# A change to a kernel

A Trainium2 kernel in Tile. Each change is traced through the code before it is run; then its result is given, and at the end why.

## The inputs

From the reference program:

~~~python
D_MODEL = 1024
BATCH = 1
SEQ = 512
DEPTH = 1
SSM_WIDTH = D_MODEL // 2
SSM_GROUP = 16
SSM_GROUPS = SSM_WIDTH // SSM_GROUP
SSM_STATE = 64
DT_MIN = 1e-3
DT_MAX = 1e-1
ATTN_HEADS = 8
ATTN_KV_HEADS = 2
HEAD_DIM = 64
ATTN_WIDTH = ATTN_HEADS * HEAD_DIM
IDX_HEADS = 8
IDX_DIM = 32
TOPK_MAX = 256
Q_BLOCK = 128
ROPE_THETA = 10000.0
NEG_BIG = -1e30
PEER_HEADS = 8
PEER_KEYS = 128
PEER_EXPERTS = PEER_KEYS * PEER_KEYS
PEER_KEY_DIM = 128
PEER_TOPK = 16
PEER_CHUNK = 128
NORM_EPS = 1e-6
IN_SPLITS = (SSM_WIDTH, ATTN_WIDTH, ATTN_KV_HEADS * HEAD_DIM, ATTN_KV_HEADS * HEAD_DIM,
             IDX_HEADS * IDX_DIM, IDX_DIM, IDX_HEADS, D_MODEL, D_MODEL)
IN_WIDTH = sum(IN_SPLITS)
kernel_name = "hybrid_s5_dsa_peer_block"
_drawn_inputs = setup_inputs
def setup_inputs(seed: int = 0) -> dict:
    key = jax.random.key(seed)
    ks = jax.random.split(key, 24)
    f32 = jnp.float32
    L, D, G, P, N = DEPTH, D_MODEL, SSM_GROUPS, SSM_STATE, SSM_GROUP
    nrm = lambda k, shape, s: jax.random.normal(k, shape, f32) * s
    x = jax.random.normal(ks[0], (BATCH, SEQ, D), f32)
    norm1_g = 1.0 + nrm(ks[1], (L, D), 0.02)
    w_in = nrm(ks[2], (L, D, IN_WIDTH), D ** -0.5)
    a_re = -0.5 * (1.0 + nrm(ks[3], (L, G, P), 0.01))
    a_im = jnp.broadcast_to(math.pi * jnp.arange(P, dtype=f32), (L, G, P)) + nrm(ks[4], (L, G, P), 0.01)
    log_dt = jax.random.uniform(ks[5], (L, G), f32, math.log(DT_MIN), math.log(DT_MAX))
    b_re = nrm(ks[6], (L, G, P, N), (2.0 * N) ** -0.5)
    b_im = nrm(ks[7], (L, G, P, N), (2.0 * N) ** -0.5)
    c_re = nrm(ks[8], (L, G, N, P), P ** -0.5)
    c_im = nrm(ks[9], (L, G, N, P), P ** -0.5)
    d_skip = nrm(ks[10], (L, SSM_WIDTH), 1.0)
    w_glu = nrm(ks[11], (L, SSM_WIDTH, SSM_WIDTH), SSM_WIDTH ** -0.5)
    w_ssm_up = nrm(ks[12], (L, SSM_WIDTH, D), SSM_WIDTH ** -0.5)
    w_attn_up = nrm(ks[13], (L, ATTN_WIDTH, D), ATTN_WIDTH ** -0.5)
    w_out = nrm(ks[14], (L, D, D), D ** -0.5)
    norm2_g = 1.0 + nrm(ks[15], (L, D), 0.02)
    peer_wq = nrm(ks[16], (L, D, PEER_HEADS * 2 * PEER_KEY_DIM), D ** -0.5)
    peer_k1 = nrm(ks[17], (L, PEER_HEADS, PEER_KEYS, PEER_KEY_DIM), PEER_KEY_DIM ** -0.5)
    peer_k2 = nrm(ks[18], (L, PEER_HEADS, PEER_KEYS, PEER_KEY_DIM), PEER_KEY_DIM ** -0.5)
    peer_u = nrm(ks[19], (L, PEER_EXPERTS, D), D ** -0.5)
    peer_v = nrm(ks[20], (L, PEER_EXPERTS, D), PEER_HEADS ** -0.5)
    norm_f_g = 1.0 + nrm(ks[21], (D,), 0.02)
    return {"x": x, "norm1_g": norm1_g, "w_in": w_in, "a_re": a_re, "a_im": a_im,
            "log_dt": log_dt, "b_re": b_re, "b_im": b_im, "c_re": c_re, "c_im": c_im,
            "d_skip": d_skip, "w_glu": w_glu, "w_ssm_up": w_ssm_up, "w_attn_up": w_attn_up,
            "w_out": w_out, "norm2_g": norm2_g, "peer_wq": peer_wq, "peer_k1": peer_k1,
            "peer_k2": peer_k2, "peer_u": peer_u, "peer_v": peer_v, "norm_f_g": norm_f_g}
def setup_inputs(seed=0):
    import zlib
    import numpy as np
    out = dict(_drawn_inputs(seed))
    spreads = {}
    factors = {'a_re': 200.0,
     'norm_f_g': 20.652,
     'a_im': 28.52,
     'log_dt': 30.248,
     'b_re': 33.376,
     'b_im': 34.304,
     'c_re': 33.48,
     'c_im': 34.928}
    for name, (base, spread) in spreads.items():
        noise = np.random.default_rng([zlib.crc32(name.encode()), seed]).standard_normal(out[name].shape)
        drawn = base * np.exp(spread * noise) if base else spread * noise
        out[name] = __import__('jax').numpy.asarray(drawn.astype(out[name].dtype))
    for name, factor in factors.items():
        out[name] = (out[name] * factor).astype(out[name].dtype)
    return out
~~~

## The kernel

This version passes the check below. Parts that the changes do not touch are left out, as marked.

~~~python
import math
from contextlib import ExitStack
import numpy as np
import concourse.bass as bass
import concourse.tile as tile
from concourse import mybir
from concourse._compat import with_exitstack
from concourse.masks import make_identity
F32 = mybir.dt.float32
F32R = mybir.dt.float32r
F16 = mybir.dt.float16
U32 = mybir.dt.uint32
I32 = mybir.dt.int32
AF = mybir.ActivationFunctionType
ALU = mybir.AluOpType
AX = mybir.AxisListType
PSUM = bass.MemoryType.PSUM
DRAM = bass.MemoryType.DRAM
T = 512
D = 1024
P = 128
NT = T // P
NKD = D // P
HEADS = 8
KEYS = 128
TOPK = 16
IDX_KEEP = 128
EPS = 1e-6
BIG = 1e30
GONE = -3e38
GSC = 2.0 ** 14
ROW_LEN = [16 // (a + 1) for a in range(16)]
ROW_START = [sum(ROW_LEN[:a]) for a in range(16)]
NCAND = sum(ROW_LEN)
TC = 16
NBLK = 9
EPB = 4
NHOLD = 36
STEP = 5.2
@with_exitstack
def block_kernel(ctx, tc, I, out, dbg=None):
    nc = tc.nc
    V, S, G, PE = nc.vector, nc.scalar, nc.gpsimd, nc.tensor
    dma = nc.sync.dma_start
    def dump(name, ap):
        if dbg is not None and name in dbg:
            dma(dbg[name], ap)
    const = ctx.enter_context(tc.tile_pool(name="const", bufs=1))
    dram = ctx.enter_context(tc.tile_pool(name="dram", bufs=1, space=DRAM))
    ident = const.tile([P, P], F32, name="ident")
    make_identity(nc, ident)
    h_d = dram.tile([NT, P, D], F32, name="h_d")
    g_d = dram.tile([(T - P) // TC, P, KEYS * TC], F32, name="g_d")
    hn0_d = dram.tile([P, D], F32, name="hn0_d")
    def split(H, L, src, e=V):
        S.copy(H, src)
        e.tensor_tensor(L, src, H.bitcast(F32), op=ALU.subtract)
    def mm3(ps, parts):
        n = len(parts)
        for i, (wh, wl, xh, xl) in enumerate(parts):
            PE.matmul(ps, wh, xh, start=(i == 0), stop=False)
            PE.matmul(ps, wh, xl, start=False, stop=False)
            PE.matmul(ps, wl, xh, start=False, stop=(i == n - 1))
    def inv_rms(pool, ss, tag):
        ms = pool.tile([P, 1], F32, name="ms", tag=tag + "ms")
        rt = pool.tile([P, 1], F32, name="rt", tag=tag + "rt")
        r = pool.tile([P, 1], F32, name="r", tag=tag + "r")
        V.tensor_scalar(ms, ss, 1.0 / D, EPS, op0=ALU.mult, op1=ALU.add)
        S.activation(rt, ms, AF.Sqrt)
        V.reciprocal(r, rt)
        V.tensor_tensor(rt, r, r, op=ALU.mult)
        V.tensor_tensor(rt, rt, ms, op=ALU.mult)
        V.tensor_scalar(rt, rt, -0.5, 1.5, op0=ALU.mult, op1=ALU.add)
        V.tensor_tensor(r, r, rt, op=ALU.mult)
        return r
    def norm_to(pool, xin, grow, outt, tag):
        ss = pool.tile([P, 1], F32, name="ss", tag=tag + "ss")
        S.activation(outt, xin, AF.Square, accum_out=ss)
        r = inv_rms(pool, ss, tag)
        V.scalar_tensor_tensor(outt, xin, r, grow, op0=ALU.mult, op1=ALU.mult)
    wts = ctx.enter_context(tc.tile_pool(name="wts", bufs=3))
    hn_stack = ctx.enter_context(ExitStack())
    hnp = hn_stack.enter_context(tc.tile_pool(name="hnp", bufs=1))
    sig_d = dram.tile([16, P, T], F32, name="sig_d")
    def tt(o, a, b, op, e=V):
        e.tensor_tensor(o, a, b, op=op)
        return o
    def cmul(orr, oi, ar, ai, br, bi, t1, t2, e=V):
        tt(t1, ar, br, ALU.mult, e)
        tt(t2, ai, bi, ALU.mult, e)
        tt(orr, t1, t2, ALU.subtract, e)
        tt(t1, ar, bi, ALU.mult, e)
        tt(t2, ai, br, ALU.mult, e)
        tt(oi, t1, t2, ALU.add, e)
    with ExitStack() as fr:
        wk = fr.enter_context(tc.tile_pool(name="wk", bufs=2))
        psm = fr.enter_context(tc.tile_pool(name="psm", bufs=5, space=PSUM))
        pst = fr.enter_context(tc.tile_pool(name="pst", bufs=2, space=PSUM))
        pso = fr.enter_context(tc.tile_pool(name="pso", bufs=1, space=PSUM))
        at = fr.enter_context(tc.tile_pool(name="at", bufs=1))
        def mmps():
            return psm.tile([P, 512], F32, name="mm", tag="mm")
        def tps():
            return pst.tile([P, 4, P], F32, name="pt", tag="pt")
        def rtile(shape=(P, 512)):
            return wk.tile(list(shape), F32, name="rp", tag="rope", bufs=4)
        def atile(shape=(P, 512)):
            return wk.tile(list(shape), F32, name="av", tag="att", bufs=5)
        def mtile(shape=(P, 512)):
            return wk.tile(list(shape), F32, name="mg", tag="mg", bufs=4)
        def whalf(src, k0, c0, n):
            raw = wts.tile([P, 4, 256], F32, name="wraw", tag="wraw")
            H = wts.tile([P, 4, 256], F32R, name="wH", tag="wH")
            L = wts.tile([P, 4, 256], F32R, name="wL", tag="wL")
            dma(raw[:, :, :n], src.rearrange("(k p) c -> p k c", p=P)[:, k0:k0 + 4, c0:c0 + n])
            for k in range(0, 4, 2):
                split(H[:, k:k + 2, :n], L[:, k:k + 2, :n], raw[:, k:k + 2, :n])
            return H, L
        def mmh(ps, parts, first, last):
            m = len(parts)
            for i, (wh, wl, xh, xl) in enumerate(parts):
                PE.matmul(ps, wh, xh, start=(first and i == 0), stop=False)
                PE.matmul(ps, wh, xl, start=False, stop=False)
                PE.matmul(ps, wl, xh, start=False, stop=(last and i == m - 1))
        def tok_chunk(src, c0, n, xH, xL, outs):
            for hf in range(2):
                H, L = whalf(src, 4 * hf, c0, n)
                for i in range(NT):
                    ts = slice(i * P, (i + 1) * P)
                    mmh(outs[i], [(xH[:, 4 * hf + k, ts], xL[:, 4 * hf + k, ts], H[:, k, :n], L[:, k, :n])
                                  for k in range(4)], hf == 0, hf == 1)
        def ch_chunk(src, c0, xH, xL, outs, kt=NKD):
            nh = kt // 4
            for hf in range(nh):
                H, L = whalf(src, 4 * hf, c0, 256)
                for c in range(2):
                    cs = slice(c * P, (c + 1) * P)
                    mmh(outs[c], [(H[:, k, cs], L[:, k, cs], xH[:, 4 * hf + k, :], xL[:, 4 * hf + k, :])
                                  for k in range(4)], hf == 0, hf == nh - 1)
        def norm_T(i, src, grow, dH, dL, save=None):
            xn = wts.tile([P, D], F32, name="xn", tag="wH")
            norm_to(wk, src, grow, xn, "n")
            if save is not None:
                dma(save, xn)
            ts = slice(i * P, (i + 1) * P)
            for kk in range(0, NKD, 4):
                pt = tps()
                for k in range(4):
                    PE.transpose(pt[:, k, :], xn[:, (kk + k) * P:(kk + k + 1) * P], ident)
                split(dH[:, kk:kk + 4, ts], dL[:, kk:kk + 4, ts], pt)
        xnH = hnp.tile([P, NKD, T], F32R, name="xnH", tag="H")
        xnL = hnp.tile([P, NKD, T], F32R, name="xnL", tag="L")
        grow = wts.tile([P, D], F32, name="grow", tag="wL")
        for i in range(NT):
            xt = wts.tile([P, D], F32, name="xt", tag="wraw")
            dma(xt, I["x"][i * P:(i + 1) * P, :])
            if i == 0:
                dma(grow, I["norm1_g"].to_broadcast([P, D]))
            norm_T(i, xt, grow, xnH, xnL)
        dump("xnH", xnH.bitcast(F32))
        ropeA = [const.tile([P, NT, 64], F32, name=f"ropeA{i}") for i in range(2)]
        ropeI = [const.tile([P, NT, 32], F32, name=f"ropeI{i}") for i in range(2)]
        for n_, t_ in (("cosA", ropeA[0]), ("sinA", ropeA[1]), ("cosI", ropeI[0]), ("sinI", ropeI[1])):
            dma(t_, I[n_].rearrange("(i p) d -> p i d", p=P))
        def rope(tabs, i, ps, nh, hd, outs):
            xc, xs = rtile(), rtile()
            hf = hd // 2
            pv = ps.rearrange("p (h d) -> p h d", d=hd)
            cv = xc[:, :nh * hd].rearrange("p (h d) -> p h d", d=hd)
            sv = xs[:, :nh * hd].rearrange("p (h d) -> p h d", d=hd)
            co, si = tabs[0][:, i, :], tabs[1][:, i, :]
            tt(cv, pv, co[:, None, :].to_broadcast([P, nh, hd]), ALU.mult)
            tt(sv[:, :, :hf], pv[:, :, hf:], si[:, None, :hf].to_broadcast([P, nh, hf]), ALU.mult)
            tt(sv[:, :, hf:], pv[:, :, :hf], si[:, None, hf:].to_broadcast([P, nh, hf]), ALU.mult)
            for o, lo, hi, rep in outs:
                a, b = cv[:, lo:hi], sv[:, lo:hi]
                if rep > 1:
                    shape = [P, hi - lo, rep, hd]
                    a = a[:, :, None, :].to_broadcast(shape)
                    b = b[:, :, None, :].to_broadcast(shape)
                tt(o, a, b, ALU.add)
        qiT = at.tile([P, 2, T], F32, name="qiT")
        kiT = at.tile([P, T], F32, name="kiT")
        wi = at.tile([P, NT, 8], F32, name="wi")
        qT = at.tile([P, 4, T], F32, name="qT")
        kT = at.tile([P, 2, T], F32, name="kT")
        vv = at.tile([P, NT, P], F32, name="vv")
        bias = [at.tile([P, (i + 1) * P], F32, name=f"bias{i}") for i in range(NT)]
        win = I["w_in"]
        with tc.tile_pool(name="s5", bufs=1) as fp:
            cnt = [0]
            def small(n=16):
                cnt[0] += 1
                return fp.tile([P, n], F32, name=f"sm{cnt[0]}")
            def ld(name, shape):
                t_ = fp.tile([P] + shape, F32, name=name)
                dma(t_, I[name])
                return t_
            are, aim, ldt, dsk = [ld(n_, [16]) for n_ in ("s5_re", "s5_im", "s5_ldt", "s5_dskip")]
            br_, bi_, cr_, ci_ = [ld(n_, [16, 16]) for n_ in ("s5_br", "s5_bi", "s5_cr", "s5_ci")]
            halfpi = const.tile([P, 1], F32, name="halfpi")
# ... lines 202 to 209 left out
            RND = 1.5 * 2.0 ** 23
# ... lines 211 to 220 left out
            ap_r = fp.tile([P, 16, 5], F32, name="ap_r")
            ap_i = fp.tile([P, 16, 5], F32, name="ap_i")
            ap_n = fp.tile([P, 16, 5], F32, name="ap_n")
# ... lines 224 to 231 left out
            rev_r = fp.tile([P, 16, 4], F32, name="rev_r")
            rev_i = fp.tile([P, 16, 4], F32, name="rev_i")
# ... lines 234 to 256 left out
            bbr = fp.tile([P, 16, 16], F32, name="bbr")
            bbi = fp.tile([P, 16, 16], F32, name="bbi")
            def half(shape, tag, name="hf"):
                return fp.tile([P] + shape, F32, name=name, tag=tag)
            def b16(a):
                return a[:, :, None].to_broadcast([P, 16, 16])
            cmul(bbr, bbi, b16(fr_), b16(fi_), br_, bi_, half([16, 16], "vr"), half([16, 16], "vi"))
            NQ = 8
            def s5_tables(q0):
                qs = slice(q0, q0 + NQ)
                def bc_s(a, n=4):
                    return a[:, qs, None, :].to_broadcast([P, NQ, n, 16])
                def bc_c(a, n=4):
                    return a[:, qs, :, None].to_broadcast([P, NQ, n, 16])
                def blockdiag(dst, a, b, op):
                    for j in range(2):
                        ps_ = slice(64 * j, 64 * j + 64)
                        tt(dst[ps_, :, :, 16 * j:16 * j + 16], a[ps_], b[ps_], op)
# ... lines 275 to 328 left out
                return ETr, ETi, Fr, Fi, Tq, Rc, Rs
            def s5_main(q0, tabs, uk, ya):
                ETr, ETi, Fr, Fi, Tq, Rc, Rs = tabs
                qs = slice(q0, q0 + NQ)
# ... lines 333 to 386 left out
            for i, ps in enumerate(pss):
                ts = slice(i * P, (i + 1) * P)
                qik = wk.tile([P, 12, 32], F32, name="qik", tag="qik")
# ... lines 390 to 399 left out
            ua = fp.tile([P, 4, 4, P], F32, name="ua", tag="ua")
# ... lines 401 to 405 left out
            uk = fp.tile([P, 16, P], F32, name="uk", tag="uk")
# ... lines 407 to 410 left out
            for i in range(NT):
                W = (i + 1) * P
                acc = bias[i]
                G.memset(acc, 0.0)
                G.affine_select(acc[:, W - P:], acc[:, W - P:], pattern=[[-1, P]], compare_op=ALU.is_ge,
                                fill=-BIG, base=0, channel_multiplier=1)
                for h in range(8 if i else 0):
                    ps = mmps()
                    rows = slice(32 * (h % 4), 32 * (h % 4) + 32)
# ... lines 420 to 424 left out
            ya = fp.tile([P, 4, 4, P], F32, name="ya", tag="ua")
            s5_main(0, tabs, uk, ya)
            tabs = s5_tables(NQ)
            s5_main(NQ, tabs, uk, ya)
            dump("ya", ya)
            for side in range(2):
                for c0 in range(0, D, 256):
                    pss = [mmps(), mmps()]
                    ch_chunk(win, 1576 + D * side + c0, xnH, xnL, pss)
                    for c in range(2):
                        sg = mtile()
                        S.activation(sg, pss[c], AF.Sigmoid)
                        dma(sig_d[8 * side + c0 // P + c], sg)
            for i in range(1, NT):
                acc = bias[i]
                m8 = wk.tile([P, 8], F32, name="m8", tag="m8")
# ... lines 441 to 466 left out
            ya_d = dram.tile([P, 4, T], F32, name="ya_d")
            dma(ya_d, ya.rearrange("p m s k -> p m (s k)"))
        lt = fr.enter_context(tc.tile_pool(name="late", bufs=1))
        yf = lt.tile([P, 4, T], F32, name="yf", tag="ya")
        dma(yf, ya_d)
        ysH = lt.tile([P, 4, T], F32R, name="ysH", tag="yH")
        ysL = lt.tile([P, 4, T], F32R, name="ysL", tag="yL")
        for m in range(4):
            split(ysH[:, m], ysL[:, m], yf[:, m])
        y2H = lt.tile([P, 4, T], F32R, name="y2H", tag="y2H")
        y2L = lt.tile([P, 4, T], F32R, name="y2L", tag="y2L")
# ... lines 478 to 492 left out
        yaH = lt.tile([P, 4, T], F32R, name="yaH", tag="yH")
        yaL = lt.tile([P, 4, T], F32R, name="yaL", tag="yL")
        for i in range(NT):
            W = (i + 1) * P
            po = pso.tile([P, 8, 64], F32, name="po", tag="po")
            sums = wk.tile([P, 8], F32, name="sums", tag="sums")
            mx = wk.tile([P, 8], F32, name="mx", tag="mx")
            for h in range(8):
# ... lines 501 to 507 left out
                nm = wk.tile([P, 1], F32, name="nm", tag="nm", bufs=3)
# ... lines 509 to 522 left out
            for b in range(4):
                PE.transpose(pt[:, b, :], yt[:, 2 * b:2 * b + 2].rearrange("p a d -> p (a d)"), ident)
            split(yaH[:, :, i * P:(i + 1) * P], yaL[:, :, i * P:(i + 1) * P], pt)
        dump("yaH", yaH.bitcast(F32))
        mgH = lt.tile([P, 8, T], F32R, name="mgH", tag="mgH")
        mgL = lt.tile([P, 8, T], F32R, name="mgL", tag="mgL")
        for c0 in range(0, D, 256):
# ... lines 530 to 533 left out
            for c in range(2):
                m = c0 // P + c
                s1, s2 = rtile(), rtile()
                dma(s1, sig_d[m])
                dma(s2, sig_d[8 + m])
                tt(s1, p1[c], s1, ALU.mult)
                tt(s2, p2[c], s2, ALU.mult)
                tt(s1, s1, s2, ALU.add)
                split(mgH[:, m], mgL[:, m], s1)
        dump("mgH", mgH.bitcast(F32))
        hts = []
        for b in range(2):
            h2 = lt.tile([P, 2, D], F32, name=f"h2{b}", tag="y2H" if b else "y2L")
            dma(h2, I["x"][2 * b * P:2 * (b + 1) * P, :].rearrange("(b p) d -> p b d", p=P))
            hts += [h2[:, 0], h2[:, 1]]
        for c0 in range(0, D, 256):
# ... lines 550 to 553 left out
        grow2 = lt.tile([P, D], F32, name="grow2", tag="ya")
        dma(grow2, I["norm2_g"].to_broadcast([P, D]))
        hnH = hnp.tile([P, NKD, T], F32R, name="hnH", tag="H")
        hnL = hnp.tile([P, NKD, T], F32R, name="hnL", tag="L")
        for i in range(NT):
            dma(h_d[i], hts[i])
            norm_T(i, hts[i], grow2, hnH, hnL, None if i else hn0_d)
        dump("hnH", hnH.bitcast(F32))
    TD = T - P
    etop = ExitStack()
    psu = etop.enter_context(tc.tile_pool(name="psu", bufs=2, space=PSUM))
    blk = etop.enter_context(tc.tile_pool(name="blk", bufs=NBLK))
    keep = etop.enter_context(tc.tile_pool(name="keep", bufs=1))
    def bt(shape, name):
        return blk.tile([P] + shape, F32, name=name, tag="blk")
    class Stream:
        def __init__(self, srcs, ahead):
            self.srcs, self.ahead, self.raws, self.n = srcs, ahead, [], 0
        def fill(self):
            while len(self.raws) < self.ahead and self.n < len(self.srcs):
                raw = wts.tile([P, D], F32, name="raw", tag="wraw")
                dma(raw, self.srcs[self.n])
                self.n += 1
                self.raws.append(raw)
        def next(self, eng):
            self.fill()
            raw = self.raws.pop(0)
            H = wts.tile([P, D], F32R, name="eH", tag="wH")
            L = wts.tile([P, D], F32R, name="eL", tag="wL")
            split(H, L, raw, eng)
            self.fill()
            return H, L
    def u_mm(W, o):
        H, L = W
        ps = psu.tile([P, 512], F32, name="pu", tag="pu")
        mm3(ps[:, :TD], [(H[:, k * P:(k + 1) * P], L[:, k * P:(k + 1) * P], hnH[:, k, P:], hnL[:, k, P:])
                         for k in range(NKD)])
        S.activation(o, ps[:, :TD], AF.Gelu_apprx_tanh)
    vtab = I["peer_v"].rearrange("(i k) d -> k i d", k=KEYS)
    srcs = [I["uT"][e] for e in range(NHOLD)]
    for e in range(KEYS):
        if NHOLD <= e + 1 < KEYS:
            srcs.append(I["uT"][e + 1])
        srcs.append(vtab[e])
    tabs = Stream(srcs, 2)
    eid = keep.tile([P, P], I32, name="eid")
    gate0 = keep.tile([P, P], F32, name="gate0")
    ctx.enter_context(tc.manual_schedule())
    with ExitStack() as up:
        tk = up.enter_context(tc.tile_pool(name="tk", bufs=1))
        psg = up.enter_context(tc.tile_pool(name="psg", bufs=4, space=PSUM))
        psx = up.enter_context(tc.tile_pool(name="psx", bufs=2, space=PSUM))
        starts = tk.tile([P, 16], F16, name="starts")
        sdif = tk.tile([P, 16], F16, name="sdif")
        ranks = tk.tile([P, 16], F16, name="ranks")
        rowc = tk.tile([P, 48], F32, name="rowc")
        dma(rowc, I["rowc"].to_broadcast([P, 48]))
        V.tensor_copy(starts, rowc[:, 0:16])
        V.tensor_copy(sdif, rowc[:, 16:32])
        V.tensor_copy(ranks, rowc[:, 32:48])
        tvs = [tk.tile([P, 16, 16], F32, name=f"tv{i}") for i in range(NT)]
        tis = [tk.tile([P, 16, 16], U32, name=f"ti{i}") for i in range(NT)]
        def best(i, hs, s, v, ix):
            for r in range(2):
                o = slice(8 * r, 8 * r + 8)
                V.max(v[:, o], s)
                V.max_index(ix[:, o], v[:, o], s)
                if r == 0:
                    V.match_replace(s, v[:, o], s, GONE)
        with tc.tile_pool(name="qw", bufs=2) as qw:
            wqv = I["peer_wq"].rearrange("(k p) c -> p k c", p=P)
            def wq_half(x):
                m2, hf = divmod(x, 2)
                raw = wts.tile([P, 4, 256], F32, name="wraw", tag="wraw")
                H = wts.tile([P, 4, 256], F32R, name="wH", tag="wH")
                L = wts.tile([P, 4, 256], F32R, name="wL", tag="wL")
                dma(raw, wqv[:, 4 * hf:4 * hf + 4, 256 * m2:256 * m2 + 256])
                for k in range(0, 4, 2):
                    split(H[:, k:k + 2], L[:, k:k + 2], raw[:, k:k + 2], G)
                return H, L
            def scores(m2, kt, qs):
                for i in range(NT):
                    ps = psx.tile([P, 2, KEYS], F32, name="px", tag="px")
                    for c in range(2):
                        PE.matmul(ps[:, c], qs[c][:, i * P:(i + 1) * P], kt[:, c], start=True, stop=True)
                    sco = tk.tile([P, 2, KEYS], F32, name="sco", tag="sco", bufs=6)
                    S.copy(sco, ps)
                    for c in range(2):
                        hs = 2 * m2 + c
                        best(i, hs, sco[:, c], tvs[i][:, hs], tis[i][:, hs])
            nxt = wq_half(0)
            late = None
            for m2 in range(8):
                kt = qw.tile([P, 2, KEYS], F32, name="kt", tag="kt")
                dma(kt[:, 0], I["k1T"][m2])
                dma(kt[:, 1], I["k2T"][m2])
                pss = [psg.tile([P, 512], F32, name="pg", tag="pg") for _ in range(2)]
                for hf in range(2):
                    H, L = nxt
                    x = 2 * m2 + hf + 1
                    nxt = wq_half(x) if x < 16 else None
                    for c in range(2):
                        cs = slice(c * P, (c + 1) * P)
                        for k in range(4):
                            x = 4 * hf + k
                            PE.matmul(pss[c], H[:, k, cs], hnH[:, x], start=(x == 0), stop=False)
                            PE.matmul(pss[c], H[:, k, cs], hnL[:, x], start=False, stop=False)
                            PE.matmul(pss[c], L[:, k, cs], hnH[:, x], start=False, stop=(x == NKD - 1))
                if late is not None:
                    scores(*late)
                qs = []
                for c in range(2):
                    qt = qw.tile([P, T], F32, name="qt", tag=f"qt{c}")
                    S.copy(qt, pss[c])
                    qs.append(qt)
                late = (m2, kt, qs)
            scores(*late)
        gb = up.enter_context(tc.tile_pool(name="gb", bufs=2))
        iota = gb.tile([P, KEYS, TC], F16, name="iota", bufs=1)
        G.iota(iota, pattern=[[1, KEYS], [0, TC]], base=0, channel_multiplier=0,
               allow_small_or_imprecise_dtypes=True)
        IT, GT, flips = {}, {}, {}
        def select(i):
            tv, ti = tvs[i], tis[i]
            ix = tk.tile([P, 16, 16], F16, name="ix", tag="ix")
            V.tensor_copy(ix, ti)
            df = tk.tile([P, 16, 16], F16, name="df", tag="df")
# ... lines 681 to 683 left out
            cd = tk.tile([P, 8, NCAND], F32, name="cd", tag="cd")
            for a in range(8):
                n_ = ROW_LEN[a]
                tt(cd[:, :, ROW_START[a]:ROW_START[a] + n_], va[:, :, 0, a:a + 1].to_broadcast([P, 8, n_]),
                   va[:, :, 1, :n_], ALU.add)
            tt(cd[:, :, ROW_START[8]:], va[:, :, 0, 8:], va[:, :, 1, 0:1].to_broadcast([P, 8, 8]), ALU.add)
            yield 2.0, None
            sv = tk.tile([P, 8, 16], F32, name="sv", tag="sv")
            si = tk.tile([P, 8, 16], U32, name="si", tag="si")
            for h in range(8):
                best(i, h, cd[:, h], sv[:, h], si[:, h])
                if h % 4 == 3:
                    yield 2.5, None
            pos = tk.tile([P, P], F16, name="pos", tag="pos")
            V.tensor_copy(pos, si.rearrange("p h k -> p (h k)"))
            res = tk.tile([P, 3, P], F32, name="res", tag="res")
            tmp = tk.tile([P, P], F32, name="tmp", tag="tmp")
            b_ = tk.tile([P, P], F16, name="b_", tag="b_")
            dv = df.rearrange("p (h s) k -> p h s k", s=2)
            hk = [P, 64, 16]
            for hh in range(2):
                js = slice(64 * hh, 64 * hh + 64)
                ge = tk.tile([P, 4, 16, 16], F16, name="ge", tag="ge")
                pr = tk.tile([P, 4, 16, 16], F16, name="pr", tag="pr")
                geh = ge.rearrange("p h k r -> p (h k) r")
                prh = pr.rearrange("p h k r -> p (h k) r")
                def lut(side, o):
                    tt(pr, ge, dv[:, 4 * hh:4 * hh + 4, side, None, :].to_broadcast([P, 4, 16, 16]), ALU.mult)
                    V.tensor_reduce(o, prh, axis=AX.X, op=ALU.add)
                tt(geh, pos[:, js, None].to_broadcast(hk), starts[:, None, :].to_broadcast(hk), ALU.is_ge)
                lut(0, res[:, 0, js])
                tt(prh, geh, sdif[:, None, :].to_broadcast(hk), ALU.mult)
                V.tensor_reduce(tmp[:, js], prh, axis=AX.X, op=ALU.add)
                tt(b_[:, js], pos[:, js], tmp[:, js], ALU.subtract)
                yield 4.0, None
                tt(geh, b_[:, js, None].to_broadcast(hk), ranks[:, None, :].to_broadcast(hk), ALU.is_ge)
                lut(1, res[:, 1, js])
                yield 3.0, None
            ex = tk.tile([P, 8, 16], F32, name="ex", tag="ex")
            tt(ex, sv, sv[:, :, 0:1].to_broadcast([P, 8, 16]), ALU.subtract)
            S.activation(ex, ex, AF.Exp)
            sm = tk.tile([P, 8], F32, name="sm", tag="sm")
            V.tensor_reduce(sm, ex, axis=AX.X, op=ALU.add)
            V.reciprocal(sm, sm)
            gd = gate0 if i == 0 else res[:, 2]
            tt(gd.rearrange("p (h k) -> p h k", h=8), ex, sm[:, :, None].to_broadcast([P, 8, 16]), ALU.mult)
            if i == 0:
                V.scalar_tensor_tensor(eid, res[:, 0], float(KEYS), res[:, 1], op0=ALU.mult, op1=ALU.add)
                yield 1.5, None
                return
            def flip():
                pt = psx.tile([P, 3, P], F32, name="px", tag="px")
                for b in range(3):
                    PE.transpose(pt[:, b], res[:, b], ident)
                IT[i] = tk.tile([P, 2, P], F16, name="IT", tag="IT", bufs=2)
                GT[i] = tk.tile([P, 2, P], F16, name="GT", tag="GT", bufs=2)
                S.copy(IT[i], pt[:, 0:2])
                S.activation(GT[i][:, 0], pt[:, 2], AF.Copy, scale=GSC)
                V.scalar_tensor_tensor(GT[i][:, 1], pt[:, 2], GSC, GT[i][:, 0], op0=ALU.mult, op1=ALU.subtract)
            flips[i] = flip
            yield 1.5, lambda: flips.pop(i, int)()
        def build_gates(i, c):
            ts = slice(c * TC, (c + 1) * TC)
            flips.pop(i, int)()
            oh = gb.tile([P, KEYS, 2, TC], F16, name="oh", tag="oh")
            ww = gb.tile([P, KEYS, 2, TC], F16, name="ww", tag="ww")
            shp = [P, KEYS, 2, TC]
            tt(oh, IT[i][:, None, :, ts].to_broadcast(shp), iota[:, :, None, :].to_broadcast(shp), ALU.is_equal)
            tt(ww, oh[:, :, 1:2, :].to_broadcast(shp), GT[i][:, None, :, ts].to_broadcast(shp), ALU.mult)
            def out_():
                stg = gb.tile([P, KEYS, TC], F32, name="stg", tag="stg")
                for t in range(0, TC, 4):
                    pg = psg.tile([P, 4, KEYS], F32, name="pg", tag="pg")
                    for x in range(4):
                        for hl in range(2):
                            PE.matmul(pg[:, x], oh[:, :, 0, t + x], ww[:, :, hl, t + x], start=(hl == 0),
                                      stop=(hl == 1))
                    S.activation(stg[:, :, t:t + 4], pg.rearrange("p x i -> p i x"), AF.Copy, scale=1.0 / GSC)
                S.dma_start(g_d[(i - 1) * (P // TC) + c], stg.rearrange("p i t -> p (i t)"))
            yield 4.5, out_
        def background():
            order = [1, 0, 2, 3]
            yield from select(order[0])
            for x, i in enumerate(order):
                more = select(order[x + 1]) if x + 1 < NT else iter(())
                for c in range(P // TC if i else 0):
                    yield from build_gates(i, c)
                    w = next(more, None)
                    if w:
                        yield w
                yield from more
        bg = background()
        hold = []
        clock = 0.0
        nxt = tabs.next(G)
        tails = []
        for e in range(NHOLD):
            if e % EPB == 0:
                hold.append(bt([EPB, TD], "hold"))
            W = nxt
            nxt = tabs.next(G) if e + 1 < NHOLD else None
            new = []
            while clock < STEP * (e + 1):
                q_ = next(bg, None)
                if q_ is None:
                    break
                clock += q_[0]
                if q_[1] is not None:
                    new.append(q_[1])
            u_mm(W, hold[-1][:, e % EPB])
            for f in tails:
                f()
            tails = new
        for q_ in bg:
            if q_[1] is not None:
                tails.append(q_[1])
        for f in tails:
            f()
    with ExitStack() as vp:
        fin = vp.enter_context(tc.tile_pool(name="fin", bufs=1))
        gp = vp.enter_context(tc.tile_pool(name="gp", bufs=2))
        ap = vp.enter_context(tc.tile_pool(name="ap", bufs=3))
        rp = vp.enter_context(tc.tile_pool(name="rp", bufs=5))
        psv = vp.enter_context(tc.tile_pool(name="psv", bufs=1, space=PSUM))
        acc = [psv.tile([P, 512], F32, name=f"acc{x}") for x in range(6)]
        GRP = 8
        NCH = TD // TC
        gts = {}
        def gates_of(e):
            g = e // GRP
            if g not in gts:
                gts[g] = gp.tile([P, NCH, GRP, TC], F32, name="gt", tag="gt")
                dma(gts[g].rearrange("p c e t -> p c (e t)"),
                    g_d.rearrange("c p x -> p c x")[:, :, g * GRP * TC:(g + 1) * GRP * TC])
            return gts[g][:, :, e % GRP, :]
        def weigh(e, hsrc):
            am = ap.tile([P, TD], F32, name="am", tag="am", bufs=2)
            AH = ap.tile([P, TD], F32R, name="AH", tag="AH")
            AL = ap.tile([P, TD], F32R, name="AL", tag="AL")
            tt(am.rearrange("p (c t) -> p c t", t=TC), hsrc.rearrange("p (c t) -> p c t", t=TC),
               gates_of(e), ALU.mult)
            split(AH, AL, am)
            return AH, AL
        def v_mm(n, W, A):
            AH, AL = A
            H, L = W
            st, sp = n == 0, n == KEYS - 1
            for i in range(NT - 1):
                ts = slice(i * P, (i + 1) * P)
                for c in range(2):
                    cs = slice(512 * c, 512 * c + 512)
                    o = acc[2 * i + c]
                    PE.matmul(o, AH[:, ts], H[:, cs], start=st, stop=False)
                    PE.matmul(o, AH[:, ts], L[:, cs], start=False, stop=False)
                    PE.matmul(o, AL[:, ts], H[:, cs], start=False, stop=sp)
        hn0 = fin.tile([P, D], F32, name="hn0")
        dma(hn0, hn0_d)
        acc0 = fin.tile([P, D], F32, name="acc0g")
        dma(acc0, h_d[0])
        dots = fin.tile([P, P], F32, name="dots")
        ucol = I["peer_u"]
        vcol = I["peer_v"]
        def gathered():
            SG = 16
            for g in range(P // SG):
                for tab in range(2):
                    for j in range(g * SG, (g + 1) * SG, 2):
                        r2 = [rp.tile([P, D], F32, name="rows", tag="rows") for _ in range(2)]
                        for x in range(2):
                            G.indirect_dma_start(
                                out=r2[x], out_offset=None, in_=vcol if tab else ucol,
                                in_offset=bass.IndirectOffsetOnAxis(ap=eid[:, j + x:j + x + 1], axis=0))
                        for x in range(2):
                            r, dj = r2[x], dots[:, j + x:j + x + 1]
                            if tab == 0:
                                V.scalar_tensor_tensor(r, r, 1.0, hn0, op0=ALU.mult, op1=ALU.mult, accum_out=dj)
                            else:
                                V.scalar_tensor_tensor(acc0, r, dj, acc0, op0=ALU.mult, op1=ALU.add)
                        yield
                    if tab == 0:
                        gs = slice(g * SG, (g + 1) * SG)
                        S.activation(dots[:, gs], dots[:, gs], AF.Gelu_apprx_tanh)
                        tt(dots[:, gs], dots[:, gs], gate0[:, gs], ALU.mult)
        gat = gathered()
        n_gat = P
        done = 0
        steps = 2 * KEYS - NHOLD - 12
        pend = None
        uw = None
        for n in range(KEYS):
            un = tabs.next(V) if NHOLD <= n + 1 < KEYS else None
            if n < NHOLD:
                hg = hold[n // EPB][:, n % EPB]
            else:
                hg = ap.tile([P, TD], F32, name="hg", tag="hg", bufs=2)
                u_mm(uw, hg)
            uw = un
            w = (n + 1) if n < NHOLD else NHOLD + 2 * (n + 1 - NHOLD)
            while done < n_gat * w / steps:
                done += 1
                if next(gat, "end") == "end":
                    break
            vw = tabs.next(V)
            A = weigh(n, hg)
            if pend is not None:
                v_mm(*pend)
            pend = (n, vw, A)
        v_mm(*pend)
        for _ in gat:
            pass
        grow3 = wts.tile([P, D], F32, name="grow3", tag="wL")
        dma(grow3, I["norm_f_g"].to_broadcast([P, D]))
        for i in range(NT):
            if i == 0:
                ht = acc0
            else:
                ht = rp.tile([P, D], F32, name="ht", tag="rows")
                dma(ht, h_d[i])
                for c in range(2):
                    cs = slice(512 * c, 512 * c + 512)
                    tt(ht[:, cs], ht[:, cs], acc[2 * (i - 1) + c], ALU.add)
            ot = rp.tile([P, D], F32, name="ot", tag="rows")
            norm_to(fin, ht, grow3, ot, "f")
            dma(out[i * P:(i + 1) * P, :], ot)
    etop.close()
    hn_stack.close()
def _rope(dim):
    pos = np.arange(T, dtype=np.float32)
    inv = np.float32(10000.0) ** (-np.arange(0, dim, 2, dtype=np.float32) / np.float32(dim))
    ang = (pos[:, None] * inv[None, :]).astype(np.float32)
    c, s = np.cos(ang), np.sin(ang)
    return np.concatenate([c, c], 1), np.concatenate([-s, s], 1)
def layout(inputs):
    a = {n: np.asarray(v) for n, v in inputs.items()}
    A = {"x": a["x"][0], "norm1_g": a["norm1_g"], "norm2_g": a["norm2_g"], "norm_f_g": a["norm_f_g"][None]}
    for n in ("w_in", "w_glu", "w_ssm_up", "w_attn_up", "w_out", "peer_wq", "peer_u", "peer_v"):
        A[n] = a[n][0]
    def gp(v):
        return v.reshape(16, 2, 64, -1).transpose(1, 2, 0, 3).reshape(128, 16, -1)
    A["s5_re"] = gp(a["a_re"][0])[:, :, 0]
    A["s5_im"] = gp(a["a_im"][0])[:, :, 0]
# ... lines 925 to 929 left out
    A["cosI"], A["sinI"] = _rope(32)
    A["k1T"] = a["peer_k1"][0].transpose(0, 2, 1)
    A["k2T"] = a["peer_k2"][0].transpose(0, 2, 1)
    A["uT"] = a["peer_u"][0].reshape(128, 128, 8, 128).transpose(1, 3, 2, 0).reshape(128, 128, 1024)
    st = np.array(ROW_START, np.float32)
    A["rowc"] = np.concatenate([st, np.diff(st, prepend=0), np.arange(16, dtype=np.float32)]).astype(np.float32)[None]
    return {n: np.ascontiguousarray(v, dtype=np.float32) for n, v in A.items()}
def kernel(**inputs):
    import concourse.bacc as bacc
    from concourse.bass_utils import run_bass_kernel_spmd
    arrays = layout(inputs)
    nc = bacc.Bacc("TRN2", target_bir_lowering=False, num_devices=1)
    I = {n: nc.dram_tensor(n, v.shape, F32, kind="ExternalInput").ap() for n, v in arrays.items()}
    out = nc.dram_tensor("out", (T, D), F32, kind="ExternalOutput").ap()
    with tile.TileContext(nc) as tc:
        block_kernel(tc, I, out)
    r = run_bass_kernel_spmd(nc, [arrays], core_ids=[0])
    return r.results[0]["out"].reshape(1, T, D)
~~~

## The check

Each version is built for the chip and then run in the instruction-level simulator with its race detector on. The run must end, and the outputs must be finite and agree with the reference within bounds. A version can fail by a data race, a semaphore race, a deadlock, NaN or inf, wrong values, a read of memory that it has not written, or a refusal by the build. The simulator fills memory that was never written with NaN and refuses most reads of bytes that still belong to an earlier tile. Tile gives a tile its slot at its first write; tiles of one tag take their slots in the order in which the code first writes them, while other ready work may be reordered; a deadlock over slots is found when the kernel is built.

## Change 1, to the kernel above

~~~diff
--- before.py
+++ after.py
@@ -36,7 +36,7 @@
 NBLK = 9
 EPB = 4
 NHOLD = 36
-STEP = 5.2
+LEAD = 8.0
 @with_exitstack
 def block_kernel(ctx, tc, I, out, dbg=None):
     nc = tc.nc
@@ -572,15 +572,18 @@
         def fill(self):
             while len(self.raws) < self.ahead and self.n < len(self.srcs):
                 raw = wts.tile([P, D], F32, name="raw", tag="wraw")
-                dma(raw, self.srcs[self.n])
+                src = self.srcs[self.n]
+                dma(raw.rearrange("p (k c) -> p k c", k=4) if len(src.shape) == 3 else raw, src)
                 self.n += 1
                 self.raws.append(raw)
-        def next(self, eng):
+        def next(self, eng, parts=1):
             self.fill()
             raw = self.raws.pop(0)
             H = wts.tile([P, D], F32R, name="eH", tag="wH")
             L = wts.tile([P, D], F32R, name="eL", tag="wL")
-            split(H, L, raw, eng)
+            w = D // parts
+            for x in range(parts):
+                split(H[:, x * w:(x + 1) * w], L[:, x * w:(x + 1) * w], raw[:, x * w:(x + 1) * w], eng)
             self.fill()
             return H, L
     def u_mm(W, o):
@@ -590,7 +593,9 @@
                          for k in range(NKD)])
         S.activation(o, ps[:, :TD], AF.Gelu_apprx_tanh)
     vtab = I["peer_v"].rearrange("(i k) d -> k i d", k=KEYS)
-    srcs = [I["uT"][e] for e in range(NHOLD)]
+    wqv = I["peer_wq"].rearrange("(k p) c -> p k c", p=P)
+    srcs = [wqv[:, 4 * hf:4 * hf + 4, 256 * m2:256 * m2 + 256] for m2 in range(8) for hf in range(2)]
+    srcs += [I["uT"][e] for e in range(NHOLD)]
     for e in range(KEYS):
         if NHOLD <= e + 1 < KEYS:
             srcs.append(I["uT"][e + 1])
@@ -621,16 +626,6 @@
                 if r == 0:
                     V.match_replace(s, v[:, o], s, GONE)
         with tc.tile_pool(name="qw", bufs=2) as qw:
-            wqv = I["peer_wq"].rearrange("(k p) c -> p k c", p=P)
-            def wq_half(x):
-                m2, hf = divmod(x, 2)
-                raw = wts.tile([P, 4, 256], F32, name="wraw", tag="wraw")
-                H = wts.tile([P, 4, 256], F32R, name="wH", tag="wH")
-                L = wts.tile([P, 4, 256], F32R, name="wL", tag="wL")
-                dma(raw, wqv[:, 4 * hf:4 * hf + 4, 256 * m2:256 * m2 + 256])
-                for k in range(0, 4, 2):
-                    split(H[:, k:k + 2], L[:, k:k + 2], raw[:, k:k + 2], G)
-                return H, L
             def scores(m2, kt, qs):
                 for i in range(NT):
                     ps = psx.tile([P, 2, KEYS], F32, name="px", tag="px")
@@ -641,17 +636,21 @@
                     for c in range(2):
                         hs = 2 * m2 + c
                         best(i, hs, sco[:, c], tvs[i][:, hs], tis[i][:, hs])
-            nxt = wq_half(0)
+            nxt = tabs.next(G, 2)
             late = None
+            kts = []
             for m2 in range(8):
-                kt = qw.tile([P, 2, KEYS], F32, name="kt", tag="kt")
-                dma(kt[:, 0], I["k1T"][m2])
-                dma(kt[:, 1], I["k2T"][m2])
+                for y in range(m2 if m2 else 0, min(m2 + 2, 8)):
+                    if y == len(kts):
+                        kt = qw.tile([P, 2, KEYS], F32, name="kt", tag="kt", bufs=4)
+                        dma(kt[:, 0], I["k1T"][y])
+                        dma(kt[:, 1], I["k2T"][y])
+                        kts.append(kt)
+                kt = kts[m2]
                 pss = [psg.tile([P, 512], F32, name="pg", tag="pg") for _ in range(2)]
                 for hf in range(2):
-                    H, L = nxt
-                    x = 2 * m2 + hf + 1
-                    nxt = wq_half(x) if x < 16 else None
+                    H, L = [v.rearrange("p (k c) -> p k c", k=4) for v in nxt]
+                    nxt = tabs.next(G, 2)
                     for c in range(2):
                         cs = slice(c * P, (c + 1) * P)
                         for k in range(4):
@@ -687,13 +686,13 @@
                 tt(cd[:, :, ROW_START[a]:ROW_START[a] + n_], va[:, :, 0, a:a + 1].to_broadcast([P, 8, n_]),
                    va[:, :, 1, :n_], ALU.add)
             tt(cd[:, :, ROW_START[8]:], va[:, :, 0, 8:], va[:, :, 1, 0:1].to_broadcast([P, 8, 8]), ALU.add)
-            yield 2.0, None
+            yield 1.7, None
             sv = tk.tile([P, 8, 16], F32, name="sv", tag="sv")
             si = tk.tile([P, 8, 16], U32, name="si", tag="si")
             for h in range(8):
                 best(i, h, cd[:, h], sv[:, h], si[:, h])
                 if h % 4 == 3:
-                    yield 2.5, None
+                    yield 4.8, None
             pos = tk.tile([P, P], F16, name="pos", tag="pos")
             V.tensor_copy(pos, si.rearrange("p h k -> p (h k)"))
             res = tk.tile([P, 3, P], F32, name="res", tag="res")
@@ -715,10 +714,10 @@
                 tt(prh, geh, sdif[:, None, :].to_broadcast(hk), ALU.mult)
                 V.tensor_reduce(tmp[:, js], prh, axis=AX.X, op=ALU.add)
                 tt(b_[:, js], pos[:, js], tmp[:, js], ALU.subtract)
-                yield 4.0, None
+                yield 5.1, None
                 tt(geh, b_[:, js, None].to_broadcast(hk), ranks[:, None, :].to_broadcast(hk), ALU.is_ge)
                 lut(1, res[:, 1, js])
-                yield 3.0, None
+                yield 3.2, None
             ex = tk.tile([P, 8, 16], F32, name="ex", tag="ex")
             tt(ex, sv, sv[:, :, 0:1].to_broadcast([P, 8, 16]), ALU.subtract)
             S.activation(ex, ex, AF.Exp)
@@ -741,7 +740,7 @@
                 S.activation(GT[i][:, 0], pt[:, 2], AF.Copy, scale=GSC)
                 V.scalar_tensor_tensor(GT[i][:, 1], pt[:, 2], GSC, GT[i][:, 0], op0=ALU.mult, op1=ALU.subtract)
             flips[i] = flip
-            yield 1.5, lambda: flips.pop(i, int)()
+            yield 1.8, lambda: flips.pop(i, int)()
         def build_gates(i, c):
             ts = slice(c * TC, (c + 1) * TC)
             flips.pop(i, int)()
@@ -774,8 +773,7 @@
                 yield from more
         bg = background()
         hold = []
-        clock = 0.0
-        nxt = tabs.next(G)
+        dve, pe = LEAD, 0.0
         tails = []
         for e in range(NHOLD):
             if e % EPB == 0:
@@ -783,20 +781,19 @@
             W = nxt
             nxt = tabs.next(G) if e + 1 < NHOLD else None
             new = []
-            while clock < STEP * (e + 1):
+            while dve < pe + 4.0 or e == NHOLD - 4:
                 q_ = next(bg, None)
                 if q_ is None:
                     break
-                clock += q_[0]
+                dve += q_[0]
                 if q_[1] is not None:
                     new.append(q_[1])
             u_mm(W, hold[-1][:, e % EPB])
+            pe += 3.95
             for f in tails:
                 f()
+                pe += 1.85
             tails = new
-        for q_ in bg:
-            if q_[1] is not None:
-                tails.append(q_[1])
         for f in tails:
             f()
     with ExitStack() as vp:
@@ -837,9 +834,7 @@
                     PE.matmul(o, AH[:, ts], L[:, cs], start=False, stop=False)
                     PE.matmul(o, AL[:, ts], H[:, cs], start=False, stop=sp)
         hn0 = fin.tile([P, D], F32, name="hn0")
-        dma(hn0, hn0_d)
         acc0 = fin.tile([P, D], F32, name="acc0g")
-        dma(acc0, h_d[0])
         dots = fin.tile([P, P], F32, name="dots")
         ucol = I["peer_u"]
         vcol = I["peer_v"]
@@ -864,6 +859,9 @@
                         gs = slice(g * SG, (g + 1) * SG)
                         S.activation(dots[:, gs], dots[:, gs], AF.Gelu_apprx_tanh)
                         tt(dots[:, gs], dots[:, gs], gate0[:, gs], ALU.mult)
+        gates_of(0)
+        dma(hn0, hn0_d)
+        dma(acc0, h_d[0])
         gat = gathered()
         n_gat = P
         done = 0
@@ -879,7 +877,7 @@
                 u_mm(uw, hg)
             uw = un
             w = (n + 1) if n < NHOLD else NHOLD + 2 * (n + 1 - NHOLD)
-            while done < n_gat * w / steps:
+            while n > 2 and done < n_gat * w / steps:
                 done += 1
                 if next(gat, "end") == "end":
                     break
~~~

### Trace

1. The hunks in order.
 - `STEP` becomes `LEAD = 8.0`.
 - `Stream.fill` gives a 3-D source a rearranged view of `raw` (tag `wraw`). `Stream.next` gains `parts` (tags `wH`, `wL`).
 - `wqv` moves up, and 16 `peer_wq` halves go in front of `srcs`.
 - `wq_half` is removed; its callers use `tabs.next(G, 2)`.
 - `kt` gets `bufs=4` and is loaded one trip ahead, through the list `kts`.
 - Weights in `select` change (1.7, 4.8, 5.1, 3.2, 1.8).
 - The hold loop is paced by `dve` and `pe`, drains `bg` at `e == NHOLD - 4`, and loses both its own `nxt = tabs.next(G)` and the final `for q_ in bg`.
 - `gates_of(0)` moves ahead of the loads of `hn0` and `acc0`. Gathers start after `n > 2`.

2. Does the stream deliver the right tile to each consumer? One `tabs.next(G, 2)` stands before the loop and 16 inside it (8 × 2), 17 calls in all. Calls 1 to 16 give the wq halves in order m2, hf; call 17 gives `uT[0]`, left in `nxt`. The hold loop takes `W = nxt` at e=0 and calls next for e+1 = 1..35, giving `uT[1..35]`. The next source is `vtab[0]`, as the V loop expects, because `un` is None until n+1 = 36. The sequence matches.

3. Are the shapes legal? A wq source is [128, 4, 256], so `raw` is viewed as [128, 4, 256]; `uT[e]` and `vtab[e]` are 2-D and take the plain branch. With `parts=2`, w = 512, and the two halves cover all 1024 columns of H and L before use. `v.rearrange("p (k c) -> p k c", k=4)` gives `H[:, k, cs]` of 128 columns. The subtract on G reads and writes SBUF only.

4. Slots of `wraw`, `wH`, `wL` (3 each). At most two raws wait in `raws`; the popped one has its split reads emitted before the second `fill`. In the wq and hold loops the current and next H/L pairs make two live. All fit.

5. `kt`. At m2=0, y runs 0, 1 and both are loaded; at m2=1, y=2 is loaded; at m2=7, range(7, 8) loads nothing. Live at once are m2-1 (in `late`), m2 and m2+1: three of four slots. The tile that reuses the slot of `kt[m2-3]` follows `scores` for m2-3, emitted in trip m2-2. This closes.

6. The hold loop's pacing. Yields of `background()`, from the printed lines (681 to 683 of `select` are hidden and no yield is assumed there): `select(1)` 1.7, 4.8, 4.8, 5.1, 3.2, 5.1, 3.2, 1.8 with a flip; then eight pairs of `build_gates(1, c)` (4.5) and a piece of `select(0)`; `select(2)` whole; eight pairs of `build_gates(2, c)` and a piece of `select(3)`; eight `build_gates(3, c)`.
 - e=0: 8.0 < 4.0 is false. e=1: 8.0 < 7.95 is false. e=2: limit 11.9, two items, dve 14.5.
 - e=9: limit 39.55, dve 35.9 to 42.2: the flip of 1 and gate (1,0). At e=10 two tails run and pe is 47.15.
 - e=16: pe 72.45, gate (1,4), dve 76.6. e=21: gate (1,7) and the end of `select(0)`, dve 103.1.
 - e=28: `select(2)` ends, dve 132.8. e=29: gate (2,0). e=30: a 1.7 piece and gate (2,1), dve 143.5.
 - e=31: a 4.8 piece, dve 148.3. The tail of (2,1) runs, so `tails` is empty and pe is 148.6.

7. e=32. The condition `e == NHOLD - 4` is true whatever `dve` is, so the `while` runs until `next(bg, None)` is None. It therefore emits, before `u_mm(32)`: gates (2,2) to (2,7) with the six remaining pieces of `select(3)` between them, then gates (3,0) to (3,7). Fourteen `build_gates` bodies are traced while every one of their `out_` closures goes into `new`, which runs only at e=33, after `u_mm(33)`.

8. Does that agree with the slots of `oh` and `ww`? Both come from `gb` with `bufs=2`. Gate (2,2) takes the slot of (2,0) and gate (2,3) that of (2,1); their last readers, in `out_`, are already emitted at e=30 and e=31. Gate (2,4) needs the slot of (2,2). The last readers of (2,2) are `PE.matmul(pg[:, x], oh[:, :, 0, t + x], ...)` in its `out_`, emitted at e=33. So the vector engine stops at `tt(oh, ...)` of gate (2,4) until PE has done those matmuls.

9. Can PE reach them? A wait alone would be harmless if nothing ahead of them on PE needed later vector work. In the drain, gate (3,0) begins with `flips.pop(i, int)()`. The flip of 3 was registered by the last piece of `select(3)` and has not run, since its lambda also sits in `new`. So the flip is emitted on the spot: `PE.transpose(pt[:, b], res[:, b], ident)`. On PE this stands before `u_mm(32)`, `u_mm(33)` and the `out_` of (2,2).
 - `res` of `select(3)` is written by `lut(...)` and `tt(gd..., ex, ...)` on the vector engine, in pieces emitted after gate (2,4).
 - Thus the transposes wait for vector work behind gate (2,4), gate (2,4) waits for matmuls behind the transposes, and neither side moves.

10. Might the order be relaxed? `ctx.enter_context(tc.manual_schedule())` is in force from before this phase, and the code relies on it for where its tails fall. With instructions kept as written, the cycle stands. The Trainium skill's PSUM page states strict FIFO for the vector and scalar queues, and its TensorE page has MATMULs stay in program order, only LDWEIGHTS being pulled ahead; a transpose is a MATMUL there. So the chip's engines would not break it either. The scalar queue is caught too: `S.activation(ex, ex, AF.Exp)` of `select(3)` waits for that same blocked vector work, and the evictions to `stg` come after it.

11. Could the kernel before the change meet this? Its weights sum to 22.5 + 58.5 + 22.5 + 58.5 + 36 = 198, and `STEP * 36` = 187.2, so only the last few gates of i=3 were left for the final drain. The flip of 3 had long run and no PE transpose stood ahead of the owed `out_` calls, so the vector engine could wait and PE still reach them. The new drain is of another kind.

12. Remaining places. The deleted `for q_ in bg` loses no work, since e=32 exhausts the generator and e=33 runs the tails. `gates_of(0)` reads `g_d` after its writers are traced, and its `gt` slot is free. `hn0` and `acc0` are loaded before the first `next(gat)`. Delayed gathers catch up by n, and `for _ in gat` ends them. No fault there.

13. Weighing. The stream, `kt` and the final phase hold up. The forced drain at e=32 sets up a cycle: gate (2,4) on two-slot `oh`, its owed `out_` on PE, and the flip of 3 ahead of it waiting on `res`. It depends on no data and on no timing, only on written order. The forecast is a deadlock, most likely reported while the kernel is built; the doubt left is how far manual scheduling lets ready work pass.

Verdict before the run: it deadlocks (chance of passing: 8 in 100).

### Result

The version deadlocked.

~~~text
DeadlockException: Deadlock detected!
Tile raw_7956 (needed by I-7957, InstDMACopy from kernel.py::576) is waiting for a slot of tag 'wraw' of pool 'wts' (bufs=3); all of that tag's slots are held by raw_7088, raw_7185, raw_7336.
Tile oh_7228 (needed by I-7230, InstTensorTensor from kernel.py::86) is waiting for a slot of tag 'oh' (without tag= or offset=, a tile's tag is its name) of pool 'gb' (bufs=2); all of that tag's slots are held by oh_7187, oh_7211.
If the tiles on a line above must be live at the same time, raise bufs= for their tag or give some of them another tag.
  line 942, in kernel: with tile.TileContext(nc) as tc:
~~~

## Trying a fix

Steps 7 to 9 found this. Tile oh_7228 needs a two-slot oh buffer; oh_7187 and oh_7211 still hold them for owed out_ calls behind the flip of 3. Tile raw_7956 is downstream: raw_7088, raw_7185, raw_7336 fill wraw. The drain must discharge closures as it builds.

~~~diff
--- before.py
+++ after.py
@@ -789,4 +789,10 @@
                 if q_[1] is not None:
                     new.append(q_[1])
+                if e == NHOLD - 4:
+                    tails += new
+                    new = []
+                    while len(tails) > 1:
+                        tails.pop(0)()
+                        pe += 1.85
             u_mm(W, hold[-1][:, e % EPB])
             pe += 3.95
~~~

The drain at e=32 now owes at most one closure before it asks for the next piece. The out_ of (2,2) precedes gate (2,4), and the out_ of (2,7) precedes the flip of 3, so PE never stands behind blocked vector work. The stg, pg and IT readers also precede reuse. The remaining risk is a hidden fault in the final phase, where gates_of(0) puts a wait on g_d ahead of later sync loads; its writers sit on the scalar queue. Chance of passing: 87 in 100.

The patched version passed the check.

The run confirms that the patch cures the build deadlock, and `gates_of(0)` hid no second fault; the patched version was not run on a chip. Thirteen `out_` calls of the drain now precede `u_mm(32)` on PE, as the flip of 3 did before the patch. “must discharge closures as it builds” is too strong: spreading the drain over more trips, untested, could also put the `out_` calls of (2,2) to (2,5), which the bodies ahead of the flip need, in front of it.

## Why change 1 failed

A stalled body is harmless only if the work that frees its slot can be reached without that body and without anything that waits behind it on its engine. The rule follows from the message, all slots of the tag being held, and from the kept written order. Before the change the final drain held only gates (3,6) and (3,7), long after the flip of 3, so nothing on PE ahead of their `out_` calls waited for them.

On a chip. The build stops while the instructions are being ordered, so no program exists and nothing reaches a chip.

The trace in hindsight. Steps 7 to 9 decided it. The pacing of step 6 recounts, up to 148.3 against 148.6, and step 11's 198 against 187.2 holds too. One clause of step 9 is false: the first write of `res` in `select(3)`, the `lut(0, ...)` of `hh` 0, is emitted after gate (2,3) and so stands ahead of gate (2,4). The other writes of `res` stand behind it, and the flip needs them, so the cycle is unchanged. The first run settles step 13's doubt: ready work passing did not rescue this order. The trace did not predict the `wraw` line, which fits step 10's remark on the scalar queue. Lines 681 to 683 were left out; step 6 assumed no yield there, and neither run contradicts that. The pass of the patched version agrees with step 12 on the final phase and with step 5 on `kt`.

To carry over. When a change drains a generator whose deferred closures release rotating tiles, count at each body the earlier ones whose closures are not yet written, against `bufs`. Where a body must wait, check whether anything ahead of the closure that frees its slot, on the closure's engines, waits for that body or for work behind it.
